# A change to a kernel

A Trainium2 kernel in Tile. Each change is traced through the code before it is run; then its result is given, and at the end why.

## The inputs

From the reference program:

~~~python
D_MODEL = 1024
BATCH = 1
SEQ = 256
DEPTH = 1
HEAD_DIM = 64
N_DIFF_HEADS = D_MODEL // 2 // (2 * HEAD_DIM)
DIFF_WIDTH = N_DIFF_HEADS * 2 * HEAD_DIM
N_DIL_HEADS = D_MODEL // 2 // HEAD_DIM
DIL_WIDTH = N_DIL_HEADS * HEAD_DIM
MIX_WIDTH = DIFF_WIDTH + DIL_WIDTH
DIL_PATTERNS = ((128, 1), (512, 4), (2048, 16))
N_BUCKETS = 32
REL_MAX_DIST = 1024
Q_BLOCK = 128
N_EXPERTS = 16
EC_K = 2
D_FF = 256 * ((8 * D_MODEL // 3 + 255) // 256)
NORM_EPS = 1e-6
SUBLN_EPS = 1e-5
NEG = -1e30
DEPTH_2 = 2
GRID_W = 64
CTX_LEN = 256
N_MIXERS = 3
ROPE_THETA = 10000.0
LN_EPS = 1e-5
RMS_EPS = 1e-6
D_FF_2 = 4 * D_MODEL
MLA_HEADS = 8
MLA_Q_RANK = 512
MLA_KV_RANK = 256
MLA_NOPE = 128
MLA_ROPE = 64
MLA_V = 128
NA_HEADS = 16
NA_HEAD_DIM = D_MODEL // NA_HEADS
NA_WIN_ROWS = 8
NA_WIN_COLS = 16
GQA_HEAD_DIM = 128
GQA_Q_HEADS = D_MODEL // GQA_HEAD_DIM
GQA_KV_HEADS = GQA_Q_HEADS // 4
GQA_GROUP = GQA_Q_HEADS // GQA_KV_HEADS
_drawn_inputs = setup_inputs
def setup_inputs(seed=0):
    out = dict(first_inputs(seed))
    for name, value in second_inputs(seed + 1).items():
        if name != "x":
            out[name + "_2"] = value
    return out
def setup_inputs(seed=0):
    import zlib
    import numpy as np
    out = dict(_drawn_inputs(seed))
    spreads = {}
    factors = {'lam_q1': 3.134,
     'lam_q2': 8.0,
     'subln_g': 4.225,
     'norm2_g': 3.586,
     'norm_f_g': 2.85,
     'mla_q_norm_2': 8.0,
     'mla_kv_norm_2': 8.0,
     'na_b_qkv_2': 8.0,
     'na_rpb_2': 8.0}
    for name, (base, spread) in spreads.items():
        noise = np.random.default_rng([zlib.crc32(name.encode()), seed]).standard_normal(out[name].shape)
        drawn = base * np.exp(spread * noise) if base else spread * noise
        out[name] = __import__('jax').numpy.asarray(drawn.astype(out[name].dtype))
    for name, factor in factors.items():
        out[name] = (out[name] * factor).astype(out[name].dtype)
    return out
~~~

## The kernel

This version passes the check below. Parts that the changes do not touch are left out, as marked.

~~~python
import math
from contextlib import ExitStack
import numpy as np
import concourse.bass as bass
import concourse.tile as tile
from concourse import mybir
F32 = mybir.dt.float32
F32R = mybir.dt.float32r
AF = mybir.ActivationFunctionType
OP = mybir.AluOpType
AX = mybir.AxisListType
PSUM = bass.MemoryType.PSUM
# ... lines 13 to 18 left out
FJ = FF // 4
# ... lines 20 to 22 left out
COLS = {}
# ... lines 24 to 45 left out
def shape_constants():
# ... lines 47 to 49 left out
    mult = (np.abs(d) <= 64).astype(int) + (d % 4 == 0) + (d % 16 == 0)
    add = np.zeros((12, 511), np.float32)
    add[4:] = np.where(mult > 0, np.log(np.maximum(mult, 1)), NEG).astype(np.float32)
# ... lines 53 to 90 left out
class Loader:
    def __init__(self, bufs):
        self.free = dict(bufs)
        self.items = []
        self.next = 0
# ... lines 96 to 98 left out
    def add(self, key, tag, fn):
        self.items.append((key, tag, fn))
    def pump(self):
        while self.next < len(self.items) and self.next != self.hold:
            key, tag, fn = self.items[self.next]
# ... lines 104 to 108 left out
            self.next += 1
# ... lines 110 to 117 left out
def pull(gen, n=1):
    for _ in range(n):
        next(gen, None)
def drain(gen):
    for _ in gen:
        pass
class Kernel:
# ... lines 125 to 138 left out
    def copy(self, out, in_):
        self.flip ^= 1
        if self.flip:
            self.nc.scalar.copy(out, in_)
        else:
            self.nc.vector.tensor_copy(out, in_)
# ... lines 145 to 163 left out
    def kp(self, w, r0, nk, c0, ncol):
        W = w.shape[-1]
        return bass.AP(tensor=w.tensor, offset=w.offset + r0 * W + c0,
# ... lines 167 to 170 left out
    def rstd(self, out, ssq, scale, eps):
        self.nc.scalar.activation(out, ssq, AF.Sqrt, bias=self.eps[eps], scale=scale)
        self.nc.vector.reciprocal(out, out)
# ... lines 174 to 181 left out
    def run(self):
        tc, nc = self.tc, self.nc
        with ExitStack() as es:
            self.const = es.enter_context(tc.tile_pool(name="const", bufs=1))
            self.dram = es.enter_context(tc.tile_pool(name="scratch", bufs=1, space=DRAM))
            self.psp = es.enter_context(tc.tile_pool(name="ps", bufs=1, space=PSUM))
            self.s8p = es.enter_context(tc.tile_pool(name="s8", bufs=5, side="right", reuse_waits="tile"))
            self.cwp = es.enter_context(tc.tile_pool(name="cw", bufs=4, side="right", reuse_waits="tile"))
            es.enter_context(tc.manual_schedule())
# ... lines 191 to 198 left out
    def pool(self, es, name, side=None):
        kw = {} if side is None else {"side": side}
        return es.enter_context(self.tc.tile_pool(name=name, bufs=1, reuse_waits="tile", **kw))
# ... lines 202 to 228 left out
    def weight_loads(self):
# ... lines 230 to 233 left out
        def add(key, shape, src, q):
# ... lines 235 to 240 left out
            if key[0] != "c":
                self.split_order.append(key)
# ... lines 243 to 283 left out
    def convert(self):
# ... lines 285 to 293 left out
        for nm in ("wh", "wl"):
            x = pool.tile([128, 2048], F32R, name=nm, tag=nm + str(s), bufs=1)
            parts.append(x[:, :n].rearrange("p (a b) -> p a b", a=n0))
        h = n0 // 2
        for s in (slice(0, h), slice(h, n0)):
            nc.scalar.copy(parts[0][:, s], t[:, s])
# ... lines 300 to 321 left out
    def ada(self, layer, pool, nbuf, loader, q, q2, vector=12):
# ... lines 323 to 337 left out
        o, _ = COLS["adab"]
        bcol = self.cols[:, o + 48 * layer:o + 48 * layer + 48]
        def collect(ch, m, rhs):
# ... lines 341 to 349 left out
            if ch in (5, 11):
                gates.append(ch)
        gates = []
        def gate_rows():
            while gates:
                ch = gates.pop()
# ... lines 356 to 364 left out
        last = None
        for ch in range(vector):
# ... lines 367 to 374 left out
            if last is not None:
                collect(*last)
            m = pool.tile([128, 512], F32, name="adam", tag="adam", bufs=1)
            self.copy(m, p)
            last = (ch, m, sel)
            if ch < 11:
                yield ch
        collect(*last)
        if vector == 12:
            gate_rows()
        for ch in range(vector, 12):
            m = pool.tile([128, 512], F32, name="adam", tag="adam", bufs=1)
            for h in range(2):
                t = loader.take(("a", ch, h))
                for g in range(4):
                    s = self.sc32[:, 4 * h + g, 0:1]
                    if h + g == 0:
                        nc.vector.tensor_scalar(m, t[:, g], s, None, op0=OP.mult)
                    else:
                        nc.vector.scalar_tensor_tensor(m, t[:, g], s, m, op0=OP.mult, op1=OP.add)
# ... lines 395 to 417 left out
    def front(self, es, right):
        tc, nc, a = self.tc, self.nc, self.a
        fw = es.enter_context(tc.tile_pool(name="fw", bufs=2))
        q = nc.gpsimd
        tbd = self.dram.tile([12, 511], F32, name="tbd")
        f1 = self.pool(es, "f1")
# ... lines 424 to 442 left out
        next(ag)
        x = self.x
        xn = self.s8([128, 2, D], "xn")
        st = f1.tile([128, 2, 2], F32, name="st")
# ... lines 447 to 449 left out
        nc.vector.tensor_tensor_reduce(xn[:, 1], x[:, 1], x[:, 1], 1.0, 0.0, op0=OP.mult, op1=OP.add,
# ... lines 451 to 453 left out
        nc.scalar.activation(xn[:, 0], x[:, 0], AF.Copy, scale=st[:, 0, 1:2])
        nc.vector.tensor_scalar(xn[:, 1], x[:, 1], st[:, 1, 1:2], None, op0=OP.mult)
# ... lines 456 to 479 left out
        n2, _ = COLS["norm2"]
# ... lines 481 to 483 left out
        def proj(i):
# ... lines 485 to 494 left out
            if part == 0:
                qt = fw.tile([128, 2, 256], F32, name="qtm", tag="qtm", bufs=1)
                nc.scalar.copy(qt, p)
                yield
                p = self.transpose_to(qt, 0, 2, "d", "qtr", self.tab("flip"))
                nc.vector.tensor_scalar(qk[g][:, h:h + 2], p, 0.125, None, op0=OP.mult)
            elif part == 1:
                nc.scalar.copy(qk[g][:, 4 + h:6 + h], p)
            else:
                c0 = g * 512 + (i % 2) * 256
                nc.scalar.copy(v[:, :, c0:c0 + 256], p)
# ... lines 506 to 508 left out
        def scores(t, qt, hs):
# ... lines 510 to 521 left out
            nc.vector.tensor_scalar(mx, mx, -1.0, None, op0=OP.mult)
            for j in range(2):
                nc.scalar.activation(e[:, j], e[:, j], AF.Exp, bias=mx[:, j:j + 1], accum_out=sm[:, j:j + 1])
            nc.vector.reciprocal(sm, sm)
            return e, sm
        def diff_a(h, qt):
            e, r = scores(h, qt, (h, h))
            nc.vector.tensor_scalar(e[:, 0], e[:, 0], r[:, 0:1], None, op0=OP.mult)
            nc.vector.tensor_scalar(e[:, 1], e[:, 1], r[:, 1:2], nlam, op0=OP.mult, op1=OP.mult)
            nc.gpsimd.tensor_add(e[:, 0], e[:, 0], e[:, 1])
            return e
        def turn(e, n, name):
            p = self.bank("d", [128, 2, 2, 128], name)
            for j in range(n):
                for kt in range(2):
                    nc.tensor.transpose(p[:, j, kt], e[:, j, kt * 128:kt * 128 + 128], self.tab("flip"))
            pt = fw.tile([128, 2, 2, 128], F32, name="pt", tag="pt")
            self.copy(pt[:, :n], p[:, :n])
            return pt
        def diff_b(h, qt, pt):
            po = self.bank("d", [128, 128], "dpv")
            for kt in range(2):
                nc.tensor.matmul(po, pt[:, 0, kt], v[:, kt, h * 128:h * 128 + 128], start=kt == 0, stop=kt == 1)
            oo = o[:, qt, h * 128:h * 128 + 128]
            nc.vector.tensor_copy(oo, po)
            jk = fw.tile([128, 128], F32, name="jk", tag="jk")
            nc.scalar.activation(jk, oo, AF.Square, accum_out=ossq[:, qt, h:h + 1])
        def dil_a(i, qt):
            e, r = scores(8 + i, qt, (4 + 2 * i, 5 + 2 * i))
            for j in range(2):
                nc.vector.tensor_scalar(e[:, j], e[:, j], r[:, j:j + 1], None, op0=OP.mult)
            return e
        def dil_b(i, qt, pt):
            po = self.bank("d", [128, 2, 64], "dpv2")
            for j in range(2):
                for kt in range(2):
                    c0 = 512 + (2 * i + j) * 64
                    nc.tensor.matmul(po[:, j], pt[:, j, kt], v[:, kt, c0:c0 + 64], start=kt == 0, stop=kt == 1)
            c0 = 512 + 2 * i * 64
            self.copy(o[:, qt, c0:c0 + 128], po.rearrange("p a b -> p (a b)"))
        g = proj(0)
        next(g)
# ... lines 564 to 566 left out
        next(g2)
# ... lines 568 to 570 left out
        for i in range(2):
            nc.vector.tensor_tensor_reduce(lj, lv[:, 2 * i], lv[:, 2 * i + 1], 1.0, 0.0, op0=OP.mult,
# ... lines 573 to 581 left out
        units = [("diff", h, qt) for h in range(4) for qt in range(2)]
        units += [("dil", i, qt) for i in range(4) for qt in range(2)]
# ... lines 584 to 589 left out
        for n in range(len(units) + 2):
            if n < len(units):
                kind, i, qt = units[n]
                pend.append((kind, i, qt, (diff_a if kind == "diff" else dil_a)(i, qt)))
            done = pend.pop(0) if n >= 2 else None
            if done:
                kind, i, qt, e = done
                pt = turn(e, 1 if kind == "diff" else 2, "dt")
            g = proj(fill[n]) if n in fill else iter(())
            next(g, None)
            if n % 2 or n >= 12:
                pull(ag)
            if done:
                (diff_b if kind == "diff" else dil_b)(i, qt, pt)
# ... lines 604 to 608 left out
            if n == 15:
                self.rstd(or_, ossq, 1.0 / 128, 1e-5)
                for t in range(2):
                    for h in range(4):
                        oo = o[:, t, h * 128:h * 128 + 128]
                        nc.vector.tensor_scalar(oo, oo, or_[:, t, h:h + 1], 1.0 - lam_init, op0=OP.mult, op1=OP.mult)
# ... lines 615 to 619 left out
        py = [self.pair("pyf") for tt in range(2)]
        for i, _ in enumerate(self.proj_out([("f", "wout", i) for i in range(4)], oT, True, py)):
# ... lines 622 to 635 left out
        for tt in range(2):
            for k in range(0, 8, 4):
                pt = self.bank("d", [128, 4, 128], "trp3")
                for j in range(4):
                    nc.tensor.transpose(pt[:, j], x[:, tt, (k + j) * 128:(k + j + 1) * 128], self.ident)
                if k == 0:
                    nc.scalar.copy(x1T[:, k:k + 4, tt * 128:tt * 128 + 128], pt)
                else:
                    nc.vector.tensor_copy(x1T[:, k:k + 4, tt * 128:tt * 128 + 128], pt)
# ... lines 645 to 652 left out
        nc.vector.scalar_tensor_tensor(nm, nm, -1.0, st[:, :, 1], op0=OP.mult, op1=OP.mult)
        for tt in range(2):
            nc.scalar.activation(aff[:, tt], p[:, tt], AF.Exp, bias=nm[:, tt:tt + 1], scale=st[:, tt, 1:2],
                                 accum_out=rs[:, tt:tt + 1])
        nc.vector.reciprocal(rs, rs)
        for tt in range(2):
            nc.vector.tensor_scalar(aff[:, tt], aff[:, tt], rs[:, tt:tt + 1], None, op0=OP.mult)
        xs = [self.s8([128, 2, D], "xn2" + n, F32R) for n in "hl"]
        for tt in range(2):
            nc.scalar.activation(xn[:, tt], x[:, tt], AF.Copy, scale=st[:, tt, 1:2])
            nc.scalar.copy(xs[0][:, tt], xn[:, tt])
# ... lines 664 to 671 left out
        for _ in range(CAP // 8):
# ... lines 673 to 715 left out
    def expert_loads(self, right):
# ... lines 717 to 720 left out
        def tile_(name):
            p = eg[le.next // 3 % 2]
# ... lines 723 to 754 left out
    def experts(self, es, right, xs, oh, slots):
        tc, nc, a = self.tc, self.nc, self.a
        le = self.le
        xp = self.pool(es, "xe")
        self.load_tabs(1, xp, nc.gpsimd)
        xeT = xp.tile([128, 8, NE * CAP], F32, name="xeT")
        def gather(k):
# ... lines 762 to 767 left out
            if k % 2:
                nc.vector.tensor_scalar(xeT[:, k], p, self.col("norm2", k), None, op0=OP.mult)
            else:
                nc.scalar.activation(xeT[:, k], p, AF.Copy, scale=self.col("norm2", k))
        ew = self.pool(es, "ew")
        self.sw = self.rows = self.pool(es, "sw")
# ... lines 774 to 776 left out
        for e in range(NE):
            ps = {n: self.pair("eg" + n[2:3]) for n in ("w_gate", "w_up")}
            if e == 0:
                gather(0)
            for k in range(8):
# ... lines 782 to 785 left out
                for n in ("w_gate", "w_up"):
                    w = le.take((n, e, k))
                    for h in range(2):
                        for j in range(4):
                            c0 = j * FJ + h * 352
                            nc.tensor.matmul(ps[n][h][32 * j:32 * j + 32, :352],
                                             xeT[:, k, e * CAP:(e + 1) * CAP], w[:, c0:c0 + 352],
# ... lines 793 to 795 left out
                while got < want:
                    got += 1
                    next(ctx, None)
# ... lines 799 to 802 left out
            for h in range(2):
                nc.scalar.activation(h2[:, h], ps["w_gate"][h][:, :352], AF.Silu)
                nc.vector.tensor_mul(h2[:, h], h2[:, h], ps["w_up"][h][:, :352])
# ... lines 806 to 810 left out
            nc.scalar.copy(hT[:, :4], p)
# ... lines 812 to 820 left out
            nc.vector.tensor_scalar(sg, self.tab("iota"), self.idxg[:, e, 0:1], self.idxg[:, e, 1:2],
                                    op0=OP.is_equal, op1=OP.mult)
            py = [self.bank("d", [128, 512], "ey%d" % h) for h in range(2)]
            for i in range(6):
                for jj in range(2 if i < 5 else 1):
# ... lines 826 to 833 left out
                    if le.next == len(le.items) and self.lw.hold:
# ... lines 835 to 837 left out
            nc.scalar.copy(ye[:, :512], py[0])
# ... lines 839 to 847 left out
    def put(self, op, sl, src, scale=None, bias=None):
        nc = self.nc
        if len(op) == 1:
            o = op[0][sl]
            if scale is None:
                self.copy(o, src)
            elif bias is None:
                nc.vector.tensor_scalar(o, src, scale, None, op0=OP.mult)
            else:
                nc.vector.tensor_scalar(o, src, scale, bias, op0=OP.mult, op1=OP.add)
# ... lines 858 to 860 left out
        if scale is not None:
            nc.scalar.activation(hi, src, AF.Copy, scale=scale)
            nc.vector.scalar_tensor_tensor(lo, src, scale, hi.bitcast(F32), op0=OP.mult, op1=OP.subtract)
        else:
            nc.scalar.copy(hi, src)
            nc.vector.tensor_sub(lo, src, hi.bitcast(F32))
    def put_steps(self, op, sl, src):
        if len(op) == 1:
            self.copy(op[0][sl], src)
            yield
            return
        self.nc.scalar.copy(op[0][sl], src)
# ... lines 873 to 880 left out
    def modulate(self, op, src, name, tag, act=False):
        t = self.cm[name]
        for k in range(0, 8, 2):
            p = self.transpose_to(src, k, 2, tag, "mtr")
            for j in range(2):
                sc, sh = t[:, 0, k + j:k + j + 1], t[:, 1, k + j:k + j + 1]
                if act:
                    self.nc.scalar.activation(op[0][:, k + j], p[:, j], AF.Identity, bias=sh, scale=sc)
# ... lines 889 to 891 left out
    def modulate_x(self, op, x, name, tt, between=None):
# ... lines 893 to 897 left out
        for k in range(0, 8, 4):
            p.append(self.bank("d", [128, 4, 128], "mtx"))
            for j in range(4):
                nc.tensor.transpose(p[-1][:, j], x[:, tt, (k + j) * 128:(k + j + 1) * 128], self.ident)
        def full(k, act):
            f = self.tw.tile([128, 2, 128], F32, name="full", tag="full", bufs=3)
            for j in (k, k + 1):
                sc, sh = t[:, 0, j:j + 1], t[:, 1, j:j + 1]
                if act:
                    nc.scalar.activation(f[:, j - k], p[j // 4][:, j % 4], AF.Identity, bias=sh, scale=sc)
                else:
                    nc.vector.tensor_scalar(f[:, j - k], p[j // 4][:, j % 4], sc, sh, op0=OP.mult, op1=OP.add)
            return f
        def high(k, act, f):
            h = hi[:, k:k + 2, ts]
            nc.scalar.copy(h, f) if act else nc.vector.tensor_copy(h, f)
# ... lines 914 to 930 left out
    def layer_norm(self, x, acc, g):
        nc = self.nc
        st = [self.rows.tile([128, 2, 6], F32, name="bst%d" % tt, tag="bst%d" % tt, bufs=1) for tt in range(2)]
        mv = [self.rows.tile([128, 4], F32, name="bmv%d" % tt, tag="bmv%d" % tt, bufs=1) for tt in range(2)]
        def step(tt, hf):
# ... lines 936 to 938 left out
            nc.vector.scalar_tensor_tensor(z, z, ALPHA, y, op0=OP.mult, op1=OP.add)
# ... lines 940 to 943 left out
    def deviation(self, mv):
        self.nc.scalar.activation(mv[:, 2:3], mv[:, 1:2], AF.Sqrt, bias=self.eps[1e-5])
        self.nc.vector.reciprocal(mv[:, 2:3], mv[:, 2:3])
    def normalise(self, x, mv, tt):
        nc = self.nc
        self.deviation(mv)
        if tt == 0:
            nc.vector.scalar_tensor_tensor(mv[:, 3:4], mv[:, 0:1], -1.0, mv[:, 2:3], op0=OP.mult, op1=OP.mult)
            nc.scalar.activation(x[:, tt], x[:, tt], AF.Identity, bias=mv[:, 3:4], scale=mv[:, 2:3])
        else:
            nc.vector.tensor_scalar(x[:, tt], x[:, tt], mv[:, 0:1], mv[:, 2:3], op0=OP.subtract, op1=OP.mult)
# ... lines 955 to 971 left out
    def rank_norm(self, p, n, dst):
        nc = self.nc
        st = self.sw.tile([128, 2], F32, name="rnst", tag="rnst", bufs=4)
        nc.scalar.activation(dst, p, AF.Square, accum_out=st[:, 0:1])
        self.rstd(st[:, 1:2], st[:, 0:1], 1.0 / n, 1e-6)
        nc.vector.tensor_scalar(dst, p, st[:, 1:2], None, op0=OP.mult)
    def mla(self, who, hT, kT, vv, kp, split, ql, mk_oT, ebuf):
# ... lines 979 to 984 left out
        for tt in range(2):
# ... lines 986 to 989 left out
            if tt == 1:
                for _, f in ws:
# ... lines 992 to 996 left out
        for tt in range(2):
# ... lines 998 to 1003 left out
            if tt == 1:
                for _, f in ws:
# ... lines 1006 to 1016 left out
        def rotated_keys():
# ... lines 1018 to 1024 left out
            nc.scalar.copy(kp, p)
# ... lines 1026 to 1028 left out
        for i in range(2):
            wu, f = self.weight((w, "ukv", i), split)
            for h2 in range(2):
                p = self.bank("d", [128, 2, 256], "pkn")
                for u in range(2):
                    for kk in range(2):
                        c0 = (2 * h2 + u) * 256
                        self.mm(p[:, u], [t[:, kk, c0:c0 + 128] for t in wu], [t[:, kk] for t in ckT],
                                kk == 0, kk == 1)
                h = 4 * i + 2 * h2
                self.copy(kT[:, h:h + 2], p)
            yield
            for tt in range(2):
# ... lines 1042 to 1045 left out
                self.copy(vv[:, tt, i * 512:(i + 1) * 512], p.rearrange("p a b -> p (a b)"))
# ... lines 1047 to 1054 left out
        keys = [(kT, kp, vv)]
        if who == 0:
            kpc = sw.tile([128, 256], F32R, name="kpc2")
            nc.scalar.copy(kpc, self.kpc)
# ... lines 1059 to 1063 left out
        scale = 192.0 ** -0.5
        qq = {}
        def query_a(hp):
# ... lines 1067 to 1073 left out
            nc.scalar.copy(qn, p)
# ... lines 1075 to 1093 left out
        def query_c(hp):
            qn, qr = qq[hp]
            if who == 0:
# ... lines 1097 to 1102 left out
                nc.scalar.copy(qp[0], p)
# ... lines 1104 to 1112 left out
        def score(n, hp, qt, qn, qp):
            if who == 0:
                ps = self.pair("msc")
            else:
                ps = [self.bank("d", [128, nk], "msc%d" % u) for u in range(2)]
            qs = slice(qt * 128, qt * 128 + 128)
            for i, (kt_, kp_, _) in enumerate(keys):
                ks = slice(i * 256, i * 256 + 256)
                for u in range(2):
                    nc.tensor.matmul(ps[u][:, ks], qn[:, u, qs], kt_[:, 2 * hp + u], start=True, stop=False)
                for u in range(2):
                    if who == 0:
                        nc.tensor.matmul(ps[u][:, ks], qp[0][:, u, qs], kp_, start=False, stop=False)
                        nc.tensor.matmul(ps[u][:, ks], qp[1][:64, u, qs], kp_[:64], start=False, stop=True)
                    else:
                        nc.tensor.matmul(ps[u][:, ks], qp[64 * u:64 * u + 64, qs], kp_[64 * u:64 * u + 64, :],
# ... lines 1129 to 1131 left out
            for u in range(2):
                nc.vector.tensor_reduce(st[:, u:u + 1], ps[u], axis=AX.X, op=OP.max)
            nc.vector.tensor_scalar(st[:, 0:2], st[:, 0:2], -scale, None, op0=OP.mult)
            for u in range(2):
                nc.scalar.activation(e[:, u], ps[u], AF.Exp, bias=st[:, u:u + 1], scale=scale,
                                     accum_out=st[:, 2 + u:3 + u])
            return e, st
        def divide(e, st):
            nc.vector.reciprocal(st[:, 2:4], st[:, 2:4])
            nc.scalar.activation(e[:, 0], e[:, 0], AF.Copy, scale=st[:, 2:3])
            nc.vector.tensor_scalar(e[:, 1], e[:, 1], st[:, 3:4], None, op0=OP.mult)
        def turn(e):
            pts = []
            for u in range(2):
                p = self.bank("d", [128, nt, 128], "mpt")
                for kt in range(nt):
                    nc.tensor.transpose(p[:, kt], e[:, u, kt * 128:kt * 128 + 128], self.ident)
                pt = sw.tile([128, nt, 128], F32, name="mptS", tag="mptS", bufs=2)
                if u == 0:
                    nc.scalar.copy(pt, p)
                else:
                    nc.vector.tensor_copy(pt, p)
                pts.append(pt)
            return pts
        def value(hp, qt, pts):
            po = self.bank("c", [128, 2, 128], "mpo")
            for u in range(2):
                h = 2 * hp + u
                for kt in range(nt):
                    nc.tensor.matmul(po[:, u], keys[kt // 2][2][:, kt % 2, h * 128:h * 128 + 128], pts[u][:, kt],
                                     start=kt == 0, stop=kt == nt - 1)
            return self.put_steps(oT, (slice(None), slice(2 * hp, 2 * hp + 2), slice(qt * 128, qt * 128 + 128)), po)
# ... lines 1164 to 1170 left out
        units = [(hp, qt) for hp in range(4) for qt in range(2)]
        es = {}
        store = iter(())
        for n in range(len(units) + 2):
            pts = None
            if n >= 2:
                pts = turn(es.pop(n - 2)[0])
            next(store, None)
# ... lines 1179 to 1182 left out
            if n >= 1 and n - 1 in es:
                divide(*es[n - 1])
            if n < len(units):
                hp, qt = units[n]
                es[n] = score(n, hp, qt, *qq[hp])
            drain(store)
            if n % 2 and n < 7:
                query_b(n // 2 + 1)
            if n >= 2:
                store = value(*units[n - 2], pts)
            yield
        drain(store)
    def resid_norm(self, x, ys, layer, which, who, g):
        nc = self.nc
        st = self.rows.tile([128, 2, 2, 6], F32, name="bst", tag="bst", bufs=1)
        mv = self.rows.tile([128, 2, 2], F32, name="bmv", tag="bmv", bufs=1)
        r = self.rows.tile([128, 2], F32, name="brs", tag="brs", bufs=1)
        for tt in range(2):
            y = ys[tt]
            z = x[:, tt].rearrange("p (a b) -> p a b", a=2)
            for hf in range(2):
                gs = g(hf)
                nc.vector.tensor_mul(y[hf], y[hf], gs)
                nc.vector.scalar_tensor_tensor(z[:, hf], z[:, hf], ALPHA, y[hf], op0=OP.mult, op1=OP.add)
# ... lines 1207 to 1209 left out
            nc.vector.reciprocal(r[:, tt:tt + 1], r[:, tt:tt + 1])
            nc.vector.tensor_scalar(x[:, tt], x[:, tt], mv[:, tt, 0:1], r[:, tt:tt + 1],
                                    op0=OP.subtract, op1=OP.mult)
            yield
    def row(self, src, off, n, bufs):
        t = self.rows.tile([128, n], F32, name="row", tag="row", bufs=bufs)
        self.nc.gpsimd.dma_start(t, self.row_bcast(src, off, n))
        return t
    def affine(self, x, gname, bname, layer, n, bufs):
        nc = self.nc
        for c0 in range(0, D, n):
            s = slice(c0, c0 + n)
            for nm, op in ((gname, OP.mult), (bname, OP.add)):
                t = self.row(self.a[nm], layer * D + c0, n, bufs)
                nc.gpsimd.tensor_tensor(x[:, :, s], x[:, :, s], t[:, None, :].to_broadcast([128, 2, n]), op=op)
    def mlp(self, who, layer, hT, split, acc, done=None, late=2):
        nc = self.nc
        w = "xc"[who]
        def hidden(c):
# ... lines 1229 to 1239 left out
            if not split:
                h = self.sw.tile([128, 2, 256], F32, name="hs", tag="mptS", bufs=2)
                nc.vector.scalar_tensor_tensor(h, p, 0.0, u, op0=OP.max, op1=OP.mult)
# ... lines 1243 to 1245 left out
            nc.vector.scalar_tensor_tensor(u, p, 0.0, u, op0=OP.max, op1=OP.mult)
            nc.scalar.copy(hs[0], u)
# ... lines 1248 to 1281 left out
        if late == 2:
            for hn in hidden(15):
                yield
            hs.append(hn)
        for c in range(whole, 16):
            ws.append(self.weight((w, "w2", layer, c), split))
# ... lines 1288 to 1291 left out
        for tt in range(2):
            for hf in range(2):
# ... lines 1294 to 1296 left out
                if tt + hf == 2:
                    for _, f in ws:
# ... lines 1299 to 1301 left out
    def proj_out(self, keys, oT, split, ys, done=None):
        if split:
# ... lines 1304 to 1316 left out
            for tt in range(2):
                for hf in range(2):
                    for i in range(2):
                        part(2 + i, tt, hf, ws[i])
                    if tt + hf == 2:
                        for _, f in ws:
# ... lines 1323 to 1328 left out
        for tt in range(2):
            for hf in range(2):
# ... lines 1331 to 1335 left out
                if tt == 1 and hf == 1:
                    for _, f in ws:
# ... lines 1338 to 1369 left out
    def ctx_stream(self):
# ... lines 1371 to 1379 left out
        def mk():
            oT.append(s8([128, 8, 256], "oT"))
# ... lines 1382 to 1385 left out
        py = {}
# ... lines 1387 to 1389 left out
                    py[tt, hf] = self.bank("c", [128, 512], "pyc")
                return py[tt, hf]
            return fn
        class Y:
            def __init__(s, tt):
                s.tt = tt
            def __getitem__(s, hf):
                return py[s.tt, hf]
        g = [self.row(self.modrow[0], (2 + 0) * 1024 + hf * 512, 512, 2) for hf in range(2)]
        rn = self.resid_norm(x, [Y(0), Y(1)], 0, 0, 1, lambda hf: g[hf])
        for tt in self.proj_out([("c", "mwo", i) for i in range(4)], oT, False,
                                [[bank(tt, hf) for hf in range(2)] for tt in range(2)]):
            if tt is not None:
                next(rn)
            yield
        drain(rn)
        hT = self.fm(8, False, None, "hcT2")
        yield from self.modulate(hT, x, "c0m", "c")
        self.affine(x, "ln1_g", "ln1_b", 0, 512, 2)
        self.debug("ca0", x)
        yield
        acc = s8([128, 2, D], "accc")
        yield from self.mlp(1, 0, hT, False, acc)
        g2 = [self.row(self.modrow[0], (2 + 1) * 1024 + hf * 512, 512, 2) for hf in range(2)]
        yield from self.resid_norm(x, [acc[:, tt].rearrange("p (a b) -> a p b", a=2) for tt in range(2)], 0, 1, 1,
                                   lambda hf: g2[hf])
        self.ctx2 = self.dram.tile([128, 2, D], F32, name="ctx2")
        nc.gpsimd.dma_start(self.ctx2, x)
        yield
    def filler(self):
        nc = self.nc
        lf = Loader({"a": 2})
        ag = self.ada(1, self.fp, 2, lf, nc.gpsimd, nc.gpsimd, ADA_VECTOR)
        next(ag)
        lf.pump()
        yield
        c2 = None
        for ch in ag:
            if ch == 4:
                self.modulation("c1a", 1, (0, 1), 1, "l2g0", "l2b0")
                self.modulation("x1a", 1, (0, 1), 0, "l2g0", "l2b0")
            if ch == ADA_VECTOR and c2 is None:
                c2 = self.s8([128, 2, D], "c2")
                nc.scalar.dma_start(c2, self.ctx2)
            yield
        self.modulation("x1m", 1, (3, 4), 0, "l1g1", "l1b1")
        self.hcT = [self.fp.tile([128, 8, 256], F32R, name="hcT" + n, tag="adaw", bufs=2) for n in "hl"]
        t = self.cm["c1a"]
        for k in range(0, 8, 2):
            p = self.transpose_to(c2, k, 2, "c", "mtr")
            for j in (k, k + 1):
                f = self.tw.tile([128, 256], F32, name="fullc", tag="full", bufs=3)
                nc.scalar.activation(f, p[:, j - k], AF.Identity, bias=t[:, 1, j:j + 1], scale=t[:, 0, j:j + 1])
                nc.scalar.copy(self.hcT[0][:, j], f)
                nc.gpsimd.tensor_sub(self.hcT[1][:, j], f, self.hcT[0][:, j].bitcast(F32))
            yield
    def na_attention(self, q, kvc, kvx):
        nc = self.nc
        rt = self.rtab
        W = 127
        bb = []
        bias = {}
        def new_bias(pool, **kw):
            b = pool.tile([128, 2, 14, 64], F32, name="nbias%d" % len(bb), **kw)
            nc.gpsimd.memset(b[:, :, 0:4], 0.0)
            nc.gpsimd.memset(b[:, :, 10:14], 0.0)
            bb.append(b)
            load_bias(len(bb) - 1)
        def load_bias(i):
            t = bb[i % 3]
            for s in range(2):
                for j in range(2):
                    nc.gpsimd.dma_start(t[64 * s:64 * s + 64, j, 4:10],
                                        bass.AP(tensor=rt.tensor,
                                                offset=rt.offset + (2 * i + j) * 15 * W + (5 - s) * W,
                                                ap=[[1, 64], [W, 6], [1, 64]]))
            m = self.tab("namask")
            nc.gpsimd.tensor_add(t[:, :, 4:10], t[:, :, 4:10],
                                 m[:, None, None, :].to_broadcast([128, 2, 6, 64]))
            bias[i] = t
# ... lines 1470 to 1476 stand in the diff
            ps = self.pair("nsc")
            qs = slice(qt * 128, qt * 128 + 128)
            for m, (kk, _) in enumerate(order(qt)):
                for j in range(2):
                    own = slice(64 * j, 64 * j + 64)
                    self.mm(ps[j][:, m * 256:m * 256 + 256], [t[own, qs] for t in q(i)], [t[own] for t in kk(i)],
                            True, True)
            e = es_[:, n % 2]
            st = pool.tile([128, 4], F32, name="nst", tag="nst", bufs=4)
            r0 = 6 if qt == 0 else 0
            for j in range(2):
                b = bias[i][:, j, r0:r0 + 8].rearrange("p a b -> p (a b)")
# ... lines 1489 to 1521 stand in the diff
        new_bias(self.fp, tag="adaw", bufs=2)
        yield
# ... lines 1524 to 1539 stand in the diff
        drain(store)
    def tail(self, es):
        tc, nc, a = self.tc, self.nc, self.a
        self.tw = self.pool(es, "tw")
        wa = self.pool(es, "wa", "right")
        ef = es.enter_context(ExitStack())
        self.fp = self.pool(ef, "fp", "right")
        e0 = es.enter_context(ExitStack())
        self.set_slots([self.pool(e0, "wb", "right"), wa, self.tw])
        fill = self.filler()
        next(fill)
        x = self.x
        st = self.tw.tile([128, 2, 2], F32, name="tst", tag="tst")
        with ExitStack() as e1:
            self.sw = self.pool(e1, "mlaw")
            for tt in range(2):
                jk = self.sw.tile([128, D], F32, name="tjk", tag="tjk", bufs=1)
                nc.scalar.activation(jk, x[:, tt], AF.Square, accum_out=st[:, tt, 0:1])
                self.rstd(st[:, tt, 1:2], st[:, tt, 0:1], 1.0 / D, 1e-6)
                nc.vector.tensor_scalar(x[:, tt], x[:, tt], st[:, tt, 1:2], None, op0=OP.mult)
            hT = self.fm(8, True, "f", "hT")
            for tt in range(2):
                self.convert()
                self.modulate_x(hT, x, "x0a", tt)
            t = self.sw.tile([128, D], F32, name="nrow", tag="tjk", bufs=1)
            nc.gpsimd.dma_start(t, self.row_bcast(a["norm_f_g"], 0, D))
            nc.gpsimd.tensor_mul(x, x, t[:, None, :].to_broadcast([128, 2, D]))
            self.debug("xf", x)
            kT, v = self.s8([128, 8, 256], "kTx"), self.s8([128, 2, D], "vx")
            kp = self.sw.tile([128, 256], F32R, name="kpx", tag="kpx")
            ql = self.sw.tile([128, 2, 512], F32, name="ql", tag="tjk", bufs=1)
            eb = self.s8([128, 2, 2, 512], "meb")
            oT = []
            def mk():
                oT.extend(self.fm(8, True, "f", "oT"))
                return oT
            n = 0
            for _ in self.mla(0, hT, kT, v, kp, True, ql, mk, lambda n: eb[:, n % 2]):
                n += 1
                if n in MLA_PULLS:
                    self.ada_tag = "c" if n < 15 else "d"
                    pull(fill)
                    self.ada_tag = "c"
        def new_acc():
            return [self.pair("accx") for tt in range(2)]
        def rows(layer, which, gn):
            return (self.row(self.modrow[layer], which * 1024, 1024, 2),
                    self.row(a[gn], layer * D, 1024, 2))
        def norm(acc, rows):
            mv, step = self.layer_norm(x, acc, rows[0])
            def done(tt, hf):
                step(tt, hf)
                if (tt, hf) == (0, 1):
                    self.normalise(x, mv[0], 0)
            return mv[1], done
        def nothing():
            pass
        def finish(mv, layer, name, gn, bn, before, between):
            hT = self.fm(8, True, "f", "hTx")
            bn = self.row(a[bn], layer * D, 1024, 2)
            before()
            self.modulate_x(hT, x, name, 0, lambda: self.normalise(x, mv, 1))
            between()
            self.modulate_x(hT, x, name, 1)
            for t, op in ((gn, OP.mult), (bn, OP.add)):
                nc.gpsimd.tensor_tensor(x, x, t[:, None, :].to_broadcast([128, 2, D]), op=op)
            return hT
        self.rows = self.pool(es, "rows")
        self.vbias = self.tw.tile([128, D], F32, name="vbias", tag="t4h", bufs=1)
        nc.gpsimd.dma_start(self.vbias, self.row_bcast(a["na_b_qkv"], 2048, D))
        acc = new_acc()
        r = rows(0, 0, "ln1_g")
        mv, done = norm(acc, r)
        for i, _ in enumerate(self.proj_out([("x", "mwo", i) for i in range(4)], oT, True, acc, done)):
            pull(fill, PROJ_PULLS[i])
        hT = finish(mv, 0, "x0m", r[1], "ln1_b", nothing, lambda: pull(fill))
        self.debug("xa0", x)
        with ExitStack() as e1:
            self.sw = self.pool(e1, "mlpw")
            acc = new_acc()
            r = rows(0, 1, "ln2_g")
            mv, done = norm(acc, r)
            n = 0
            for _ in self.mlp(0, 0, hT, True, acc, done, 1):
# ... lines 1624 to 1636 left out
            o, _ = COLS["bqkv"]
            nc.vector.tensor_scalar(self.bq, self.cols[:, o:o + 8], 0.125, None, op0=OP.mult)
# ... lines 1639 to 1642 left out
            def qt(t):
                if t % 4 == 0 and len(ql) == t // 4:
                    n = "lh"[t // 4]
                    ql.append(self.tw.tile([128, 4, 256], F32R, name="ql" + n, tag="t4" + n, bufs=1))
# ... lines 1647 to 1654 left out
        with ExitStack() as e1:
# ... lines 1656 to 1659 left out
            next(att)
# ... lines 1661 to 1666 left out
            for i in range(4):
                g = self.na_proj(*self.weight(("x", "qkv", 0, i), True), 0, i, hT, qt, "d")
                next(g)
                drain(prev)
                next(g)
# ... lines 1672 to 1681 left out
        r = rows(1, 0, "ln1_g")
        mv, done = norm(acc, r)
        drain(self.proj_out([("x", "nwo", i) for i in range(4)], oT, True, acc, done))
        with ExitStack() as e1:
# ... lines 1686 to 1692 left out
            g = self.row(self.modrow[1], 1024, 1024, 2)
            mv, step = self.layer_norm(x, acc, g)
            def store(q, tt, hf):
                s = slice(hf * 512, hf * 512 + 512)
                q.dma_start(a["out"][tt * 128:tt * 128 + 128, s], x[:, tt, s])
            def last(tt, hf):
# ... lines 1699 to 1705 left out
                for hf in range(2):
                    s = slice(hf * 512, hf * 512 + 512)
                    z = x[:, tt, s]
                    if tt == 0:
                        nc.gpsimd.tensor_mul(z, z, lg[:, s])
                        nc.gpsimd.tensor_add(z, z, lb[:, s])
                        store(nc.gpsimd, tt, hf)
                    else:
                        nc.vector.scalar_tensor_tensor(z, z, mv[1][:, 0:1], lg[:, s], op0=OP.subtract, op1=OP.mult)
                        nc.vector.scalar_tensor_tensor(z, z, mv[1][:, 2:3], lb[:, s], op0=OP.mult, op1=OP.add)
                        store(nc.sync, tt, hf)
            drain(self.mlp(0, 1, hT, True, acc, last))
# ... lines 1718 to 1762 left out
~~~

## The check

Each version is built for the chip and then run in the instruction-level simulator with its race detector on. The run must end, and the outputs must be finite and agree with the reference within bounds. A version can fail by a data race, a semaphore race, a deadlock, NaN or inf, wrong values, a read of memory that it has not written, or a refusal by the build. The simulator fills memory that was never written with NaN and refuses most reads of bytes that still belong to an earlier tile. Tile gives a tile its slot at its first write; tiles of one tag take their slots in the order in which the code first writes them, while other ready work may be reordered; a deadlock over slots is found when the kernel is built.

## Change 1, to the kernel above

~~~diff
--- before.py
+++ after.py
@@ -1470,7 +1470,7 @@
         for i in range(2):
             new_bias(self.sw)
         oT, pool = yield
-        pts_ = self.rows.tile([128, 2, 4, 128], F32, name="npt", tag="row", bufs=2)
+        pts = [self.rows.tile([128, 2, 4, 128], F32, name="npt", tag="row", bufs=2) for _ in range(2)]
         def order(qt):
             return [kvx, kvc] if qt == 0 else [kvc, kvx]
         def score(n, i, qt):
@@ -1489,33 +1489,25 @@
                 nc.vector.tensor_tensor_reduce(e[:, j], ps[j], b, 1.0, -3e38, op0=OP.add, op1=OP.max,
                                                accum_out=st[:, j:j + 1])
             nc.vector.tensor_scalar(st[:, 0:2], st[:, 0:2], -1.0, None, op0=OP.mult)
+            return e, st
+        def power(e, st):
             for j in range(2):
                 nc.scalar.activation(e[:, j], e[:, j], AF.Exp, bias=st[:, j:j + 1], accum_out=st[:, 2 + j:3 + j])
-            return e, st
-        def divide(e, st):
-            nc.vector.reciprocal(st[:, 2:4], st[:, 2:4])
-            nc.scalar.activation(e[:, 0], e[:, 0], AF.Copy, scale=st[:, 2:3])
-            nc.vector.tensor_scalar(e[:, 1], e[:, 1], st[:, 3:4], None, op0=OP.mult)
         def turn(e):
-            pts = []
+            ps = []
             for j in range(2):
                 p = self.bank("d", [128, 4, 128], "npt")
                 for kt in range(4):
                     nc.tensor.transpose(p[:, kt], e[:, j, kt * 128:kt * 128 + 128], self.tab("flip64"))
-                pt = pts_[:, j]
-                if j == 0:
-                    nc.scalar.copy(pt, p)
-                else:
-                    nc.vector.tensor_copy(pt, p)
-                pts.append(pt)
-            return pts
+                ps.append(p)
+            return ps
         def value(i, qt, pts):
             po = self.bank("c", [128, 128], "npo")
             for kt in range(4):
                 vv = order(qt)[kt // 2][1]
                 for j in range(2):
                     c0 = (2 * i + j) * 64
-                    nc.tensor.matmul(po[64 * j:64 * j + 64, :], vv[:, kt % 2, c0:c0 + 64], pts[j][:, kt],
+                    nc.tensor.matmul(po[64 * j:64 * j + 64, :], vv[:, kt % 2, c0:c0 + 64], pts[:, j, kt],
                                      start=kt == 0, stop=kt == 3, skip_group_check=True)
             return self.put_steps(oT, (slice(None), i, slice(qt * 128, qt * 128 + 128)), po)
         es_ = self.fp.tile([128, 2, 2, 512], F32, name="nes", tag="adaw", bufs=2)
@@ -1524,16 +1516,27 @@
         units = [(i, qt) for i in range(8) for qt in range(2)]
         es = {}
         store = iter(())
-        for n in range(len(units) + 2):
-            pts = turn(es.pop(n - 2)[0]) if n >= 2 else None
-            next(store, None)
-            if n >= 1 and n - 1 in es:
-                divide(*es[n - 1])
+        for n in range(len(units) + 3):
+            last = es.get(n - 1)
+            if last:
+                nc.vector.reciprocal(last[1][:, 2:4], last[1][:, 2:4])
             if n < len(units):
                 es[n] = score(n, *units[n])
+            turned = turn(es[n - 2][0]) if n - 2 in es else None
+            if turned:
+                nc.scalar.copy(pts[n % 2][:, 0], turned[0])
+            next(store, None)
+            if last:
+                e, st = last
+                nc.scalar.activation(e[:, 0], e[:, 0], AF.Copy, scale=st[:, 2:3])
+                nc.vector.tensor_scalar(e[:, 1], e[:, 1], st[:, 3:4], None, op0=OP.mult)
+            if n < len(units):
+                power(*es[n])
+            if turned:
+                nc.vector.tensor_copy(pts[n % 2][:, 1], turned[1])
             drain(store)
-            if n >= 2:
-                store = value(*units[n - 2], pts)
+            if n >= 3:
+                store = value(*units[n - 3], pts[(n - 1) % 2])
             if n % 2 and n // 2 + 3 < 8:
                 load_bias(n // 2 + 3)
             yield
~~~

### Trace

1. The hunks, in the diff's order.
 - `pts_` (one `npt` tile, tag `row`) becomes `pts`, two tiles of `[128, 2, 4, 128]` F32 under the same tag with `bufs=2`.
 - `score` loses its two `Exp` activations, which move into a new `power(e, st)`. `divide` is removed and its three instructions go into the loop.
 - `turn` returns its two PSUM banks (tag `d`, `[128, 4, 128]`) without copying them. The local name `ps` now means those banks.
 - `value` indexes `pts[:, j, kt]` in place of `pts[j][:, kt]`.
 - The loop runs `len(units) + 3` trips. `score(n)` comes before `turn(es[n - 2][0])`, and `value` handles unit n-3. `es` is read by `get` and index and is no longer popped.
 - Unchanged: `es_ = self.fp.tile([128, 2, 2, 512], F32, name="nes", tag="adaw", bufs=2)` and, in `score`, `e = es_[:, n % 2]`.

2. The `npt` tiles. Each holds 2·4·128·4 = 4096 bytes per partition, the size of a 1024-column `row` tile, so a slot does not grow. Trip 2 first writes `pts[0]` and trip 3 first writes `pts[1]`. Both slots of `row` are then taken until trip 18. The next printed `row` users are `rows(1, 0, "ln1_g")`, after the attention block. Whether a `row` tile is opened inside the block is not shown (lines 1656 to 1681). From the printed lines, earlier `row` tiles are used up in `finish`, so nothing shown forms a cycle.

3. Indices of `pts`. Trip n writes `pts[n % 2]` for unit n-2. Trip n+1 reads `pts[(n+1-1) % 2]`, which is `pts[n % 2]`, for unit n+1-3 = n-2. Trip 2 writes `pts[0]` and trip 3 reads `pts[0]` for unit 0. Trip 17 writes `pts[1]` for unit 15, and trip 18 reads `pts[17 % 2]`, which is `pts[1]`. Both halves, j = 0 and j = 1, are written before the read. The shape of `pts[:, j, kt]` is `[128, 128]`, as before. The indexing closes.

4. Lifetimes in `es`. At trip 0, `es.get(-1)` is None. At trip 16, `es.get(15)` is a tuple. At trip 17, `es.get(16)` is None and `es[15]` is turned. At trip 18, `n - 2 in es` asks for 16 and is false, so nothing is turned. No KeyError arises.

5. PSUM. `turn` holds two `d` banks until the ScalarE copy of `turned[0]` and the VectorE copy of `turned[1]`. Each `[128, 4, 128]` F32 tile is 2 KiB, exactly one bank, so the two copies on two engines touch different banks. No other `d` allocation stands between the two copies in this loop, and `d` already serves pairs elsewhere (`ey0` and `ey1`). `po` takes tag `c`. No bank conflict appears here.

6. Exponential and normalisation order. For unit n, `score(n)` writes biased scores and the negated maxima, and `power` writes the exponentials and sums on the same trip. Trip n+1 runs `reciprocal` on `st[:, 2:4]` and then scales both halves. `st` rotates over 4 slots and unit n's is last read on trip n+1, so it is still held. This part is sound for unit n itself.

7. The score buffer. `es_` has two halves, and unit n uses half n % 2. Does unit n-2 leave its half before unit n enters? In the removed loop `turn(es.pop(n - 2)[0])` stood first, ahead of `score`. In the new loop the order is `es[n] = score(n, *units[n])` and then `turned = turn(es[n - 2][0])`.

8. Trip 2 by hand. `es[0][0]` is `es_[:, 0]`, holding normalised probabilities of unit 0 after trip 1. `score(2, ...)` takes `e = es_[:, 2 % 2]`, the same `es_[:, 0]`. Its `tensor_tensor_reduce(e[:, j], ps[j], b, ...)` overwrites both j halves, all 512 columns. Then `turn(es[0][0])` transposes `es_[:, 0]`. Tile tracks read-after-write in program order, so the transposes wait for unit 2's reduces. They read unit 2's biased scores, before `power` replaces them with exponentials.

9. Is this a race? No: the transposes are ordered after the write and `power(*es[2])` is ordered after the transposes. The bytes were written and belong to a live tile, so it is not an illegal read either. It is the wrong content, on every schedule.

10. Middle trip 9: `score(9)` fills `es_[:, 1]`, then `turn(es[7][0])` reads `es_[:, 1]`, which now holds raw scores of unit 9. Trip 15 does the same for unit 13. Trips 16 and 17 have no `score`, so units 14 and 15 alone come out right. Units 0 to 13 are wrong.

11. How large are the wrong numbers? `b` is the bias with `m = self.tab("namask")` added in rows 4:10, and `score` uses rows 6:14 or 0:8, so four grid rows of each unit carry the mask. The values of `namask` are left out. The printed table beside it in `shape_constants` masks with `NEG`, and the reference has `NEG = -1e30`. Keys outside a 16-column window in a 64-column grid need such an entry.

12. With -1e30 in the scores, the transposes pass it on and `value` multiplies it by `vv`, giving about 1e30 to 1e32, still finite in fp32. `put_steps` and `proj_out` keep that magnitude. `layer_norm` then takes statistics of `z`: the variance is a square, about 1e60, above the fp32 limit of 3.4e38. It becomes inf, and combining the partial statistics can give NaN. `deviation` reads that variance for `Sqrt`. If `namask` held a modest constant instead, the outcome would be finite wrong values.

13. Other places. `put_steps` still gets its `next(store, None)` and `drain(store)` before the following `value`. The bias for unit pair i is loaded by `load_bias(n // 2 + 3)` as before, after `score` on the odd trip. Neither adds a fault.

14. Weighing. The overwrite in step 8 is certain. The build should accept the kernel and the race detector has an ordered chain to look at. Masked raw scores are used in place of probabilities, so the most likely first sign is an overflow in the variance of the following layer norm. The nearest alternative is plain wrong values, if the unseen mask is small.

Verdict before the run: it produces NaN or inf (chance of passing: 3 in 100).

### Result

The version produced NaN or inf.

~~~text
NonfiniteError: bst0_13053 has 512 nonfinite elements, 33.33333333333333%
~~~

## Trying a fix

Step 8 found this fault. `bst0` is `layer_norm`'s `[128, 2, 6]` statistics tile: 512 of its 1536 elements is 33.33 percent, likely the overflowed squares of step 12. The repair must put `turn(es[n - 2][0])` before `score(n)`; a third score half would need unproven space.

~~~diff
--- before.py
+++ after.py
@@ -1521,7 +1521,7 @@
             if last:
                 nc.vector.reciprocal(last[1][:, 2:4], last[1][:, 2:4])
+            turned = turn(es[n - 2][0]) if n - 2 in es else None
             if n < len(units):
                 es[n] = score(n, *units[n])
-            turned = turn(es[n - 2][0]) if n - 2 in es else None
             if turned:
                 nc.scalar.copy(pts[n % 2][:, 0], turned[0])
~~~

The transposes of unit n-2 now precede unit n's reduces in program order, so Tile makes the overwrite of their shared half wait for them. The split-off `power`, the later copies and the third pipeline stage stay. Two `d` banks are held across `score`, which takes the `nsc` pair and shows no `d` request. The remaining risk is the left-out bank helpers or the nineteenth yield meeting a consumer that counts trips; both look unlikely. Chance of passing: 91 in 100.

The patched version passed the check.

The pass confirms that the order of `turn` and `score` was the fault; it does not test the reading of `bst0` or a third score half, and the patched version was not run on a chip. The patch cures the fault. It gives up one part of the change, `score(n)` written ahead of the transposes. "The repair must put" is too strong, since a third half is another cure where space allows.

## Why change 1 failed

Tile keeps the order in which the program writes its conflicting accesses to one buffer; it does not know which unit a read was meant for. With two halves indexed by `n % 2`, unit n-2's last read therefore has to be written before unit n's first write. That follows from the code's program order. Before the change `turn(es.pop(n - 2)[0])` opened the trip and supplied it. The program itself computes the wrong data, so a chip would be harmed too (not run).

The trace in hindsight. The forecast was right, by the true cause. Steps 7 and 8 decided it.

One detail in step 2 is false: "Both slots of `row` are then taken until trip 18". Trip 17 reads `pts[16 % 2]`, so `pts[0]` has its last read there; only `pts[1]` lasts until trip 18. Nothing hangs on it.

Steps 11 and 12 rested on the left-out `namask` values. The nonfinite statistics favour a huge mask entry over a modest one, and show nonfinite values already in the partial statistics. Step 2 rested partly on left-out `row` users; the patched version keeps those two tiles and passes. No second fault showed.

To carry over. When a software-pipelined loop is reordered over a buffer indexed by `n % k`, check that unit n-k's last read is written before unit n's first write; Tile preserves the written order and will not report the wrong one.
